# A change to a kernel

A Trainium2 kernel in Tile. Each change is traced through the code before it is run; then its result is given, and at the end why.

## The reference

~~~python
import jax, jax.numpy as jnp
from jax import lax
import numpy as np
D_MODEL = 1024
BATCH = 1
SEQ = 1024
DEPTH = 1
N_HEADS = 8
HEAD_DIM = 64
ATTN_WIDTH = N_HEADS * HEAD_DIM
IDX_HEADS = 8
IDX_DIM = 64
TOPK_MAX = 256
Q_BLOCK = 128
POOL_WINDOWS = (2, 4, 8, 16)
POOL_GROUPS = len(POOL_WINDOWS)
POOL_GROUP_DIM = 128
POOL_WIDTH = POOL_GROUPS * POOL_GROUP_DIM
D_FF = 2816
ROPE_THETA = 10000.0
EPS = 1e-6
SPLITS = (ATTN_WIDTH, HEAD_DIM, HEAD_DIM, IDX_HEADS * IDX_DIM, IDX_DIM, IDX_HEADS,
          POOL_WIDTH, D_MODEL, D_MODEL)
D_IN = sum(SPLITS)
SPLIT_POINTS = [int(c) for c in np.cumsum(SPLITS)[:-1]]
kernel_name = "hybrid_dsa_pool_macaron_block"
def rms_norm(x, g):
    xf = x.astype(jnp.float32)
    y = xf * lax.rsqrt(jnp.mean(xf * xf, axis=-1, keepdims=True) + EPS)
    return (y * g.astype(jnp.float32)).astype(x.dtype)
def rope_tables(positions, dim):
    inv_freq = ROPE_THETA ** (-jnp.arange(0, dim, 2, dtype=jnp.float32) / dim)
    ang = positions.astype(jnp.float32)[..., None] * inv_freq
    return jnp.cos(ang), jnp.sin(ang)
def apply_rope(x, cos, sin):
    xf = x.astype(jnp.float32)
    half = xf.shape[-1] // 2
    x1, x2 = xf[..., :half], xf[..., half:]
    return jnp.concatenate([x1 * cos - x2 * sin, x2 * cos + x1 * sin], axis=-1).astype(x.dtype)
def swiglu(h, w1, w3, w2):
    return (jax.nn.silu(h @ w1) * (h @ w3)) @ w2
def dsa_attention(q, k, v, qi, ki, wi, topk):
    B, S = q.shape[0], q.shape[1]
    n_blocks = S // Q_BLOCK
    scale = HEAD_DIM ** -0.5
    idx_scale = (IDX_DIM ** -0.5) * (IDX_HEADS ** -0.5)
    key_pos = jnp.arange(S)
    gather = jax.vmap(lambda t, i: t[i])
    def block(bi):
        start = bi * Q_BLOCK
        qb = lax.dynamic_slice_in_dim(q, start, Q_BLOCK, axis=1)
        qib = lax.dynamic_slice_in_dim(qi, start, Q_BLOCK, axis=1)
        wib = lax.dynamic_slice_in_dim(wi, start, Q_BLOCK, axis=1)
        qpos = start + jnp.arange(Q_BLOCK)
        causal = key_pos[None, :] <= qpos[:, None]
        dots = jnp.einsum('bqhd,bsd->bqhs', qib, ki).astype(jnp.float32)
        score = jnp.einsum('bqhs,bqh->bqs', jax.nn.relu(dots), wib.astype(jnp.float32)) * idx_scale
        score = jnp.where(causal[None], score, -jnp.inf)
        _, sel = lax.top_k(score, topk)
        valid = sel <= qpos[None, :, None]
        ks = gather(k, sel)
        vs = gather(v, sel)
        logits = jnp.einsum('bqhd,bqkd->bqhk', qb, ks).astype(jnp.float32) * scale
        logits = jnp.where(valid[:, :, None, :], logits, -jnp.inf)
        p = jax.nn.softmax(logits, axis=-1).astype(v.dtype)
        return jnp.einsum('bqhk,bqkd->bqhd', p, vs)
    out = lax.map(block, jnp.arange(n_blocks))
    return out.transpose(1, 0, 2, 3, 4).reshape(B, S, N_HEADS * HEAD_DIM)
def multiscale_pool(u, w, b, scale):
    B, S = u.shape[0], u.shape[1]
    ug = u.reshape(B, S, POOL_GROUPS, POOL_GROUP_DIM)
    count_base = jnp.arange(1, S + 1, dtype=jnp.float32)[None, :, None]
    outs = []
    for g, win in enumerate(POOL_WINDOWS):
        xg = ug[:, :, g].astype(jnp.float32)
        c = jnp.cumsum(xg, axis=1)
        lag = jnp.pad(c[:, :-win], ((0, 0), (win, 0), (0, 0)))
        mean = (c - lag) / jnp.minimum(count_base, float(win))
        outs.append(mean - xg)
    pooled = jnp.stack(outs, axis=2).astype(u.dtype)
    mixed = jnp.einsum('bsgc,gcd->bsgd', pooled, w) + b
    return mixed.reshape(B, S, POOL_WIDTH) * scale
def setup_inputs(seed: int = 0) -> dict:
    key = jax.random.key(seed)
    ks = jax.random.split(key, 24)
    L = DEPTH
    f32 = jnp.float32
    def nrm(k, shape, fan_in):
        return jax.random.normal(k, shape, f32) * (fan_in ** -0.5)
    def gain(k, shape):
        return 1.0 + 0.02 * jax.random.normal(k, shape, f32)
    return {
        "x": jax.random.normal(ks[0], (BATCH, SEQ, D_MODEL), f32),
        "positions": jnp.broadcast_to(jnp.arange(SEQ, dtype=jnp.int32), (BATCH, SEQ)),
        "ffn1_norm": gain(ks[1], (L, D_MODEL)),
        "ffn1_w1": nrm(ks[2], (L, D_MODEL, D_FF), D_MODEL),
        "ffn1_w3": nrm(ks[3], (L, D_MODEL, D_FF), D_MODEL),
        "ffn1_w2": nrm(ks[4], (L, D_FF, D_MODEL), D_FF),
        "mix_norm": gain(ks[5], (L, D_MODEL)),
        "w_in": nrm(ks[6], (L, D_MODEL, D_IN), D_MODEL),
        "q_norm": gain(ks[7], (L, HEAD_DIM)),
        "k_norm": gain(ks[8], (L, HEAD_DIM)),
        "pool_w": nrm(ks[9], (L, POOL_GROUPS, POOL_GROUP_DIM, POOL_GROUP_DIM), POOL_GROUP_DIM),
        "pool_b": 0.02 * jax.random.normal(ks[10], (L, POOL_GROUPS, POOL_GROUP_DIM), f32),
        "pool_scale": gain(ks[11], (L, POOL_WIDTH)),
        "proj_attn": nrm(ks[12], (L, ATTN_WIDTH, D_MODEL), ATTN_WIDTH),
        "proj_pool": nrm(ks[13], (L, POOL_WIDTH, D_MODEL), POOL_WIDTH),
        "w_out": nrm(ks[14], (L, D_MODEL, D_MODEL), D_MODEL),
        "ffn2_norm": gain(ks[15], (L, D_MODEL)),
        "ffn2_w1": nrm(ks[16], (L, D_MODEL, D_FF), D_MODEL),
        "ffn2_w3": nrm(ks[17], (L, D_MODEL, D_FF), D_MODEL),
        "ffn2_w2": nrm(ks[18], (L, D_FF, D_MODEL), D_FF),
    }
def reference(x, positions, ffn1_norm, ffn1_w1, ffn1_w3, ffn1_w2, mix_norm, w_in, q_norm, k_norm,
              pool_w, pool_b, pool_scale, proj_attn, proj_pool, w_out,
              ffn2_norm, ffn2_w1, ffn2_w3, ffn2_w2):
    B, S = x.shape[0], x.shape[1]
    topk = min(TOPK_MAX, S // 4)
    cos, sin = rope_tables(positions, HEAD_DIM)
    cos_h, sin_h = cos[:, :, None, :], sin[:, :, None, :]
    for l in range(DEPTH):
        x = x + 0.5 * swiglu(rms_norm(x, ffn1_norm[l]), ffn1_w1[l], ffn1_w3[l], ffn1_w2[l])
        h = rms_norm(x, mix_norm[l])
        z = h @ w_in[l]
        q, k, v, qi, ki, wi, u, g_attn, g_pool = jnp.split(z, SPLIT_POINTS, axis=-1)
        q = apply_rope(rms_norm(q.reshape(B, S, N_HEADS, HEAD_DIM), q_norm[l]), cos_h, sin_h)
        k = apply_rope(rms_norm(k, k_norm[l]), cos, sin)
        qi = apply_rope(qi.reshape(B, S, IDX_HEADS, IDX_DIM), cos_h, sin_h)
        ki = apply_rope(ki, cos, sin)
        y_attn = dsa_attention(q, k, v, qi, ki, wi, topk)
        y_pool = multiscale_pool(u, pool_w[l], pool_b[l], pool_scale[l])
        merged = (jax.nn.sigmoid(g_attn) * (y_attn @ proj_attn[l])
                  + jax.nn.sigmoid(g_pool) * (y_pool @ proj_pool[l]))
        x = x + merged @ w_out[l]
        x = x + 0.5 * swiglu(rms_norm(x, ffn2_norm[l]), ffn2_w1[l], ffn2_w3[l], ffn2_w2[l])
    return x
_drawn_inputs = setup_inputs
def setup_inputs(seed=0):
    import zlib
    import numpy as np
    out = dict(_drawn_inputs(seed))
    spreads = {}
    factors = {'ffn1_norm': 5.604,
     'mix_norm': 4.856,
     'q_norm': 8.0,
     'k_norm': 8.0,
     'pool_b': 5.43,
     'pool_scale': 6.535,
     'ffn2_norm': 7.906}
    for name, (base, spread) in spreads.items():
        noise = np.random.default_rng([zlib.crc32(name.encode()), seed]).standard_normal(out[name].shape)
        drawn = base * np.exp(spread * noise) if base else spread * noise
        out[name] = __import__('jax').numpy.asarray(drawn.astype(out[name].dtype))
    for name, factor in factors.items():
        out[name] = (out[name] * factor).astype(out[name].dtype)
    return out
~~~

## The kernel

This version passes the check below. Parts that the changes do not touch are left out, as marked.

~~~python
import concourse.bass as bass
import concourse.tile as tile
from concourse import mybir
from concourse.masks import make_identity
# ... lines 5 to 10 stand in the diff
S = 1024
D = 1024
FF = 2816
NB = S // 128
ND = D // 128
NF = FF // 128
NPAIR = NF // 2
H = 8
HD = 64
TOPK = 256
C_Q, C_K, C_V, C_QI, C_KI, C_WI, C_U, C_GA, C_GP = 0, 512, 576, 640, 1152, 1216, 1224, 1736, 2760
WINDOWS = (2, 4, 8, 16)
# ... lines 23 to 29 stand in the diff
            0.0749894231557846, 0.05623413249850273, 0.04216964915394783, 0.03162277489900589,
            0.023713737726211548, 0.017782794311642647, 0.013335213996469975, 0.009999999776482582,
# ... lines 32 to 38 left out
for _i in range(4):
    _sh = 127 - 12 * (_i + 1)
    _q = _rest >> _sh
    TWO_PI_PIECES.append(float(_q) * 2.0 ** (_lead - 12 * (_i + 1)))
    _rest -= _q << _sh
# ... lines 44 to 50 stand in the diff
        self.i, self.out = ins, out
        self.pe_t = self.dv_t = 0.0
        self.bg = None
# ... lines 54 to 66 left out
    def f(self, kib, *shape):
        return self.cut(self.fa, self.F_END, kib, shape)
    def r(self, kib, *shape):
        return self.cut(self.ra, self.R_END, kib, shape)
# ... lines 71 to 77 left out
        self.nc.tensor.matmul(out, rr(lhsT), rr(rhs), start=start, stop=stop)
        self.pe_t += max(108.0, rhs.free_size() * 0.4219)
    def tp(self, out, in_):
        self.nc.tensor.transpose(out, in_, self.ident)
        self.pe_t += 109.0
    def dve(self, n, fn, *a, **k):
        self.pump()
        self.dv_t = max(self.dv_t, self.pe_t) + 80.0 + 1.06 * n
        fn(*a, **k)
    def pump(self):
        while self.bg is not None and self.dv_t < self.pe_t:
            self.bg_step()
# ... lines 90 to 95 left out
    def split(self, hi, lo, src, lo_on="dve"):
        nc = self.nc
        nc.scalar.copy(rr(hi), src)
        if lo_on == "dve":
            self.dve(src.free_size(), nc.vector.tensor_tensor, rr(lo), src, hi, op=OP.subtract)
        else:
            nc.gpsimd.tensor_tensor(rr(lo), src, hi, op=OP.subtract)
    def rsqrt(self, y, v, t):
# ... lines 104 to 110 stand in the diff
            V.tensor_tensor(y, y, t, op=OP.mult)
        self.dv_t += 900
    def constants(self):
# ... lines 114 to 117 left out
        self.st = self.f(4.5, 128)
        self.cols = self.f(5.0, 128)
# ... lines 120 to 125 stand in the diff
        for j in range(16):
            nc.gpsimd.memset(self.cnt[:, j:j + 1], float(j + 1))
        nc.vector.reciprocal(self.cnt, self.cnt)
    def small_inputs(self):
# ... lines 130 to 133 left out
        nc.scalar.dma_start(pos.bitcast(I32)[0:8, :], self.i["positions"][0].rearrange("(b p) -> b p", p=128))
# ... lines 135 to 142 left out
    def rope_tables(self):
        nc = self.nc
        V = nc.vector
# ... lines 146 to 148 left out
        V.tensor_scalar(k, ang, 0.15915494309189535, ROUND, op0=OP.mult, op1=OP.add)
# ... lines 150 to 152 left out
        V.tensor_tensor(k, k, kh, op=OP.subtract)
        p = TWO_PI_PIECES
        for q, c in ((kh, p[0]), (kh, p[1]), (k, p[0]), (kh, p[2]), (k, p[1]), (kh, p[3]), (k, p[2]), (k, p[3])):
            V.scalar_tensor_tensor(ang, q, -c, ang, op0=OP.mult, op1=OP.add)
        V.tensor_scalar(ang, ang, 3.1415925, -3.1415925, op0=OP.min, op1=OP.max)
        V.scalar_tensor_tensor(k, ang, -1.0, ang, op0=OP.mult, op1=OP.max)
        V.tensor_scalar(k, k, -1.0, 1.5707963267948966, op0=OP.mult, op1=OP.add)
        A = nc.scalar
        A.activation(self.sin[:, :, 32:64], ang, AF.Sin)
# ... lines 162 to 180 stand in the diff
        tt = t.rearrange("p a (c n) -> p (a c) n", n=128)
        for c in range(ND):
            self.tp(tt[:, c], hnat[:, c * 128:(c + 1) * 128])
        hi, lo = (self.H[:, j, :, b * 128:(b + 1) * 128] for j in range(2))
        nc.scalar.copy(rr(hi), tt)
        self.dve(1024, nc.vector.tensor_tensor, rr(lo), tt, hi, op=OP.subtract)
    def gain_row(self, dst, src):
        self.nc.scalar.dma_start(dst, src.to_broadcast([128, D]))
    def wide(self, z, whi, wlo, src, n, cols=((0, 512), (512, 1024))):
        zf = z.rearrange("p a n -> p (a n)")
        for c in range(n):
            for j, (w, s) in enumerate(((whi, 0), (whi, 1), (wlo, 0))):
                for a, b in cols:
                    self.mm(zf[:, a:b], w[:, c], src(s, c)[:, a:b], start=(c == 0 and j == 0),
                            stop=(c == n - 1 and j == 2))
# ... lines 196 to 208 left out
    def ffn(self, w1, w3, w2, begin, start, hooks, last):
        nc = self.nc
        raw = [self.f(o, 8, 256) for o in (38, 46)]
        w2raw = self.f(54, 2, 1024)
        spl = [self.r(o, 2, 8, 128) for o in (64, 72, 80, 88)]
        w2s = [self.r(o, 2, 1024) for o in (96, 104)]
        at = [self.r(o, 2, 1024) for o in (112, 120, 128)]
# ... lines 216 to 237 left out
        def finish(f, z1, z3):
            a = at[f % 3]
            nc.scalar.activation(tmp, z1.rearrange("p a n -> p (a n)"), AF.Silu)
            self.dve(1024, nc.vector.tensor_tensor, tmp, z3.rearrange("p a n -> p (a n)"), tmp, op=OP.mult)
            self.split(a[:, 0], a[:, 1], tmp)
# ... lines 243 to 245 left out
        for p in range(NPAIR):
            for f in range(2):
                u = 4 * p + 2 * f
# ... lines 249 to 261 stand in the diff
                    load2(0)
                    split13(3)
                else:
                    self.wide(z1, spl[u % 4][:, 0], spl[u % 4][:, 1], self.h, ND)
                    split13(u + 3)
                    hooks(u)
                    self.wide(z3, spl[(u + 1) % 4][:, 0], spl[(u + 1) % 4][:, 1], self.h, ND)
                finish(2 * p + f, z1, z3)
# ... lines 270 to 280 left out
    def rope(self, out, x, n, b, t1, t2):
        P = self.nc.gpsimd
# ... lines 283 to 285 left out
        P.tensor_tensor(t1, x, c, op=OP.mult)
        P.tensor_tensor(t2[:, :, 0:32], x[:, :, 32:64], s0, op=OP.mult)
        P.tensor_tensor(t2[:, :, 32:64], x[:, :, 0:32], s1, op=OP.mult)
        P.tensor_tensor(out, t1, t2, op=OP.add)
    def narrow(self, b, parts, n, which=(0, 1)):
        t = self.ps()
        for c in range(ND):
            h = [self.H[:, s, c, b * 128:(b + 1) * 128] for s in range(2)]
            for j, (s, w) in enumerate(((0, 0), (0, 1), (1, 0))):
                for k in which:
                    self.mm(t[:, k, 0:n], h[s], parts[k][w](c), start=(c == 0 and j == 0), stop=(c == ND - 1 and j == 2))
        return t
    def ab_places(self):
        self.abraw = [self.fa[:, 38 * 256 + k * 2336:38 * 256 + (k + 1) * 2336].rearrange("p (c e) -> p c e", e=292)
# ... lines 300 to 302 left out
        b0 = self.ra[:, o + 3 * 2336:o + 3 * 2336 + 1168].rearrange("p (c e) -> p c e", e=292)
        b1 = self.r(120, 4, 292)
# ... lines 305 to 317 stand in the diff
        i, f, r = self.i, self.f, self.r
        winv = i["w_in"][0].rearrange("(c p) e -> p c e", p=128)
        flat = lambda t: t.rearrange("p a n -> p (a n)")
        zab = [f(26.5, 584), f(29, 584)]
# ... lines 322 to 326 left out
        Ss, o = {}, 6.0
        for b in range(2, NB):
# ... lines 329 to 341 stand in the diff
        def split_unit(u):
            if u < 20:
                k = u % 2
                s = ring[u % 3]
                self.split(s[:, 0], s[:, 1], raws[(u // 2) % 2][:, :, k * 128:(k + 1) * 128], "pool")
                if k == 1:
                    load_pair(u // 2 + 2)
        def unit(u):
            z = self.ps()
            s = ring[u % 3]
            self.wide(z, s[:, 0], s[:, 1], self.h, ND)
# ... lines 353 to 365 stand in the diff
            self.rope(rt1[:, 0:n], z3, n, b, rt1[:, 0:n], rt2[:, 0:n])
            if b >= 2:
                A.copy(rr(qn[:, 0:8, 0]), rt1[:, 0:8])
                self.dve(512, V.tensor_tensor, qn[:, 0:8, 1], rt1[:, 0:8], qn[:, 0:8, 0], op=OP.subtract)
            kk = rt1[:, n - 1:n].to_broadcast([128, 2, 64])
            A.copy(rr(qn[:, 8]), kk)
            self.dve(128, V.tensor_tensor, qn[:, 9], kk, qn[:, 8], op=OP.subtract)
        def idx_turn(b):
            if b >= 2:
                t = self.ps().rearrange("p a (c n) -> p (a c) n", n=128)
                for h in range(8):
                    self.tp(t[:, h], flat(qn[:, h]))
                A.copy(rr(qiS[b % 2]), t)
            t = self.ps()
            for j in range(2):
                self.tp(t[:, 0, j * 128:(j + 1) * 128], flat(qn[:, 8 + j]))
            A.copy(rr(kiS[:, :, b * 128:(b + 1) * 128]), t[:, 0, 0:256].rearrange("p (a n) -> p a n", a=2))
        def idx_scores(b):
            L = (b + 1) * 128
            sc = Ss[b]
            for h in range(8):
                t = self.ps()
                for j in range(2):
                    for n in range(0, L, 512):
                        w = min(512, L - n)
                        self.mm(t[:, n // 512, 0:w], qiS[b % 2][:, h], kiS[:, j, n:n + w], start=(j == 0), stop=(j == 1))
                rb = rbuf[h % 2][:, 0:L]
                A.activation(rb, flat(t)[:, 0:L], AF.Relu)
                w = self.wi[:, b * 8 + h:b * 8 + h + 1]
                if h == 0:
# ... lines 396 to 452 stand in the diff
                dst = pt[k % 2]
                P.tensor_tensor(dst[:, m:], src[:, m:], src[:, :S - m], op=OP.add)
                A.copy(dst[:, 0:m], src[:, 0:m])
                src, m, k = dst, 2 * m, k + 1
            dst = pt[k % 2]
            self.dve(w, V.tensor_tensor, src[:, 0:w], src[:, 0:w], self.cnt[:, 0:w], op=OP.mult)
# ... lines 459 to 468 stand in the diff
            self.split(ypool[g][:, 0], ypool[g][:, 1], y, "pool")
# ... lines 470 to 490 stand in the diff
            k = e % 2
            self.split(pp[:, 0], pp[:, 1], ppraw[:, :, k * 128:k * 128 + 128], "pool")
            if k == 1:
# ... lines 494 to 528 stand in the diff
            z = zcd[b % 2]
            y, t1, t2 = sets[b % 2]
            A.copy(z.rearrange("p (a n) -> p a n", a=2), t[:, :, 0:320])
            z3 = z[:, 0:576].rearrange("p (h d) -> p h d", d=64)
            A.activation(t1, z3, AF.Square)
            ss, yv, tv = (self.st[:, 72 + 9 * j:81 + 9 * j] for j in range(3))
            self.dve(576, V.tensor_reduce, ss, t1, op=OP.add, axis=AX.X)
            V.tensor_scalar(ss, ss, 1.0 / HD, EPS, op0=OP.mult, op1=OP.add)
            self.rsqrt(yv, ss, tv)
            self.dve(576, V.tensor_tensor, y, z3, yv.unsqueeze(2).to_broadcast([128, 9, 64]), op=OP.mult)
# ... lines 539 to 570 stand in the diff
            if e < 8:
# ... lines 572 to 579 stand in the diff
            A.copy(rr(qS[b % 2]), t)
        def logits(s):
            b, h = divmod(s, 8)
            L = (b + 1) * 128
# ... lines 584 to 587 left out
            for j in range(2):
                for n in range(0, L, 512):
                    w = min(512, L - n)
                    self.mm(t[:, n // 512, 0:w], qS[b % 2][:, h], kS[:, j, n:n + w], start=(j == 0), stop=(j == 1))
            p = lbuf[s % 4][:, 0:L]
# ... lines 593 to 602 stand in the diff
            b, h = divmod(s, 8)
            p = lbuf[s % 4]
            dst = pT[(s // 2) % 2]
            t = self.ps().rearrange("p a (c n) -> p (a c) n", n=128)
            for c in range(b + 1):
                self.tp(t[:, c], p[:, c * 128:(c + 1) * 128])
            hi, lo = (dst[:, j, 0:b + 1, h % 2] for j in range(2))
            A.copy(rr(hi), t[:, 0:b + 1])
            self.dve((b + 1) * 128, V.tensor_tensor, rr(lo), t[:, 0:b + 1], hi, op=OP.subtract)
        def mixv(s):
            b, h = divmod(s, 8)
            src = pT[(s // 2) % 2]
            o = self.ps()[:, 0, 0:256]
            for c in range(b + 1):
                for j in range(2):
                    self.mm(o, flat(vS[:, c]), flat(src[:, j, c]), start=(c == 0 and j == 0), stop=(c == b and j == 1))
            hp = h // 2
            for k in range(2):
                rows = slice(64 * k, 64 * k + 64)
                A.copy(ybot[rows], o[64:128, 128 * k:128 * k + 128])
                self.dve(128, V.tensor_tensor, ybuf[rows, hp], o[0:64, 128 * k:128 * k + 128], ybot[rows], op=OP.add)
# ... lines 624 to 635 stand in the diff
                mixv(s - 3)
            if s in (40, 44):
                split_pa((s - 40) // 4)
        self.bg = None
# ... lines 640 to 678 left out
    def run(self):
        tc, nc, i = self.tc, self.nc, self.i
        with tc.tile_pool(name="arena", bufs=1) as pool, \
                tc.tile_pool(name="acc", bufs=1, space=bass.MemoryType.PSUM) as pp, \
                tc.tile_pool(name="spill", bufs=1, space=bass.MemoryType.DRAM) as dr:
# ... lines 684 to 686 left out
            self.d_x = dr.tile([8, 128, 1024], F32, name="d_x")
            self.d_pool = dr.tile([8, 128, 1024], F32, name="d_pool")
            self.d_gate = dr.tile([8, 128, 1024], F32, name="d_gate")
            self.X = self.f(6, 8, 1024)
            self.H = self.r(0, 2, 8, 1024)
            xv = i["x"][0].rearrange("(b p) d -> b p d", p=128)
# ... lines 693 to 701 stand in the diff
                self.gain_row(gain, i["ffn1_norm"])
                load13(0, 0)
                for b in range(2, 4):
                    nc.sync.dma_start(self.X[:, b], xv[b])
                load13(0, 1)
# ... lines 707 to 740 stand in the diff
                load13(0, 1)
                self.gain_row(gain, i["ffn2_norm"])
                for b in range(NB):
# ... lines 744 to 757 stand in the diff
_INS = ["x", "positions", "ffn1_norm", "ffn1_w1", "ffn1_w3", "ffn1_w2", "mix_norm", "w_in", "q_norm", "k_norm",
        "pool_w", "pool_b", "pool_scale", "proj_attn", "proj_pool", "w_out", "ffn2_norm", "ffn2_w1", "ffn2_w3",
        "ffn2_w2"]
def kernel(**inputs):
    import numpy as _np
    import concourse.bacc as _bacc
    from concourse.bass_utils import run_bass_kernel_spmd as _run
# ... lines 765 to 775 left out
~~~

## The check

Each version is built for the chip and then run in the instruction-level simulator with its race detector on. The run must end, and the outputs must be finite and agree with the reference within bounds. A version can fail by a data race, a semaphore race, a deadlock, NaN or inf, wrong values, a read of memory that it has not written, or a refusal by the build. The simulator fills memory that was never written with NaN and refuses most reads of bytes that still belong to an earlier tile. Tile gives a tile its slot at its first write; tiles of one tag take their slots in the order in which the code first writes them, while other ready work may be reordered; a deadlock over slots is found when the kernel is built. The race detector takes semaphore waits and drains, with what follows from them, as order. Queue order serves between TensorE's matmuls and transposes, except in the row-tile case below; on another engine it does not order a compute instruction's write after an earlier compute instruction's read, whatever the distance. It also counts as data races, when nothing orders them, two engines on one PSUM bank and 32-partition quadrant, reads included; two matmuls from different row tiles of one tiling mode into one bank and quadrant; and two Pool instructions in which different Q7 cores both read or both write the same 16 partitions, the cores being counted from each operand's start partition. A wait on an engine's compute instruction covers its earlier compute instructions. Most reads of SBUF or PSUM bytes last written under another tensor's name are refused, padding included.

## Change 1, to the kernel above

~~~diff
--- before.py
+++ after.py
@@ -5,6 +5,7 @@
 F32 = mybir.dt.float32
 F32R = mybir.dt.float32r
 I32 = mybir.dt.int32
+F16 = mybir.dt.float16
 AF = mybir.ActivationFunctionType
 OP = mybir.AluOpType
 AX = mybir.AxisListType
@@ -23,7 +24,6 @@
 EPS = 1e-6
 IDX_SCALE = (64.0 ** -0.5) * (8.0 ** -0.5)
 BIG = 1e30
-TAKEN = -3e38
 ROUND = 12582912.0
 INV_FREQ = [1.0, 0.7498942017555237, 0.5623413324356079, 0.4216965138912201, 0.3162277638912201,
             0.23713737726211548, 0.17782793939113617, 0.1333521455526352, 0.10000000149011612,
@@ -44,7 +44,7 @@
 def rr(ap):
     return ap.bitcast(F32R)
 class Block:
-    F_END = 70
+    F_END = 71
     R_END = 136
     def __init__(self, tc, ins, out):
         self.tc, self.nc = tc, tc.nc
@@ -104,7 +104,7 @@
         V = self.nc.vector
         V.tensor_scalar(t.bitcast(I32), v.bitcast(I32), 1, None, op0=OP.logical_shift_right)
         V.tensor_scalar(y.bitcast(I32), t.bitcast(I32), -1.0, float(0x5F3759DF), op0=OP.mult, op1=OP.add)
-        for _ in range(4):
+        for _ in range(3):
             V.tensor_tensor(t, y, y, op=OP.mult)
             V.tensor_tensor(t, t, v, op=OP.mult)
             V.tensor_scalar(t, t, -0.5, 1.5, op0=OP.mult, op1=OP.add)
@@ -120,6 +120,7 @@
         self.inv = self.f(5.5, 32)
         self.cnt = self.f(5.625, 16)
         self.wi = self.f(5.6875, 64)
+        self.state = self.f(70, 256)
         make_identity(nc, self.ident)
         for j, v in enumerate(INV_FREQ):
             nc.gpsimd.memset(self.inv[:, j:j + 1], v)
@@ -162,19 +163,24 @@
         A.activation(self.cos[:, :, 0:32], k, AF.Sin)
         A.copy(self.cos[:, :, 32:64], self.cos[:, :, 0:32])
         A.mul(self.sin[:, :, 0:32], self.sin[:, :, 32:64], -1.0)
-    def norm_front(self, b, gain, hnat):
+    def norm_square(self, b, hnat):
+        self.nc.scalar.activation(hnat, self.X[:, b], AF.Square, accum_out=self.st[:, b:b + 1])
+    def norm_stats(self, b, n):
+        ss, y, t = (self.st[:, 8 * j + b:8 * j + b + n] for j in range(3))
+        self.dve(0, self.nc.vector.tensor_scalar, ss, ss, 1.0 / D, EPS, op0=OP.mult, op1=OP.add)
+        self.rsqrt(y, ss, t)
+    def norm_scale(self, b, gain, hnat, both=True):
         nc = self.nc
-        x = self.X[:, b]
-        o = 4 * b
-        ss, y, t = (self.st[:, o + j:o + j + 1] for j in range(3))
-        nc.scalar.activation(hnat, x, AF.Square, accum_out=ss)
-        self.dve(0, nc.vector.tensor_scalar, ss, ss, 1.0 / D, EPS, op0=OP.mult, op1=OP.add)
-        self.rsqrt(y, ss, t)
-        if b % 2:
+        x, y = self.X[:, b], self.st[:, 8 + b:9 + b]
+        if both and b % 2:
             nc.scalar.activation(hnat, x, AF.Copy, scale=y)
             nc.gpsimd.tensor_tensor(hnat, hnat, gain, op=OP.mult)
         else:
             self.dve(1024, nc.vector.scalar_tensor_tensor, hnat, x, y, gain, op0=OP.mult, op1=OP.mult)
+    def norm_front(self, b, gain, hnat):
+        self.norm_square(b, hnat)
+        self.norm_stats(b, 1)
+        self.norm_scale(b, gain, hnat)
     def norm_back(self, b, hnat):
         nc = self.nc
         t = self.ps()
@@ -249,13 +255,17 @@
                 z1, z3 = self.ps(), self.ps()
                 if u == 0:
                     self.open = ((self.nps - 1) % 4, (self.nps - 2) % 4)
+                    def quarter(z, k, q):
+                        self.wide(z, spl[k][:, 0], spl[k][:, 1], self.h, ND, ((q * 256, q * 256 + 256),))
                     for q in range(4):
                         start(q)
-                        cols = ((q * 256, q * 256 + 256),)
-                        self.wide(z1, spl[0][:, 0], spl[0][:, 1], self.h, ND, cols)
+                        quarter(z1, 0, q)
                         if q == 0:
                             split13(1)
-                        self.wide(z3, spl[1][:, 0], spl[1][:, 1], self.h, ND, cols)
+                        if q == 1:
+                            quarter(z3, 1, 0)
+                        if q >= 1:
+                            quarter(z3, 1, q)
                         if q == 2:
                             split13(2)
                     self.open = ()
@@ -305,13 +315,17 @@
         self.ab_tiles = (t, b0, b1)
         whole = lambda x: lambda c: x[:, c]
         self.ab = [[whole(t[0]), whole(t[1])], [whole(t[2]), lambda c: b0[:, c] if c < 4 else b1[:, c - 4]]]
-    def ab_split(self):
+    def ab_split(self, step):
         t, b0, b1 = self.ab_tiles
-        nc = self.nc
-        self.split(t[0], t[1], self.abraw[0], "pool")
-        nc.scalar.copy(rr(t[2]), self.abraw[1])
-        nc.gpsimd.tensor_tensor(rr(b0), self.abraw[1][:, 0:4], t[2][:, 0:4], op=OP.subtract)
-        nc.gpsimd.tensor_tensor(rr(b1), self.abraw[1][:, 4:8], t[2][:, 4:8], op=OP.subtract)
+        nc, raw = self.nc, self.abraw
+        if step == 0:
+            nc.scalar.copy(rr(t[0]), raw[0])
+        elif step == 1:
+            nc.gpsimd.tensor_tensor(rr(t[1]), raw[0], t[0], op=OP.subtract)
+        else:
+            nc.scalar.copy(rr(t[2]), raw[1])
+            nc.gpsimd.tensor_tensor(rr(b0), raw[1][:, 0:4], t[2][:, 0:4], op=OP.subtract)
+            nc.gpsimd.tensor_tensor(rr(b1), raw[1][:, 4:8], t[2][:, 4:8], op=OP.subtract)
     def mix(self, nback):
         nc = self.nc
         A, V, P = nc.scalar, nc.vector, nc.gpsimd
@@ -329,13 +343,13 @@
             Ss[b] = f(o, (b + 1) * 128)
             o += 0.5 * (b + 1)
         Wk = f(22.5, 1024)
-        m8 = self.st[:, 64:72]
         tri = f(37, 256)
-        pwraw = f(34, 4, 128)
+        pwraw = f(34.5, 4, 128)
         raws = [f(38, 8, 256), f(46, 8, 256)]
         ring = [r(o, 2, 8, 128) for o in (112, 64, 72)]
-        cols20 = [C_U + 128 * g for g in range(4)] + [C_GP + 128 * e for e in range(8)] + \
-                 [C_GA + 128 * e for e in range(8)]
+        tile_of = lambda c, a, n: [c + 128 * e for e in range(a, a + n)]
+        cols20 = tile_of(C_U, 0, 2) + tile_of(C_GA, 0, 2) + tile_of(C_U, 2, 2) + tile_of(C_GA, 2, 2) + \
+            tile_of(C_GP, 0, 8) + tile_of(C_GA, 4, 4)
         def load_pair(j):
             if j < 10:
                 nc.sync.dma_start(raws[j % 2], winv[:, :, cols20[2 * j]:cols20[2 * j] + 256])
@@ -353,13 +367,15 @@
             return flat(z)
         def idx_cols(b):
             return self.narrow(b, self.ab, 292, which=(0, 1) if b >= 2 else (1,))
-        def idx_front(b, t):
+        def idx_take(b, t):
             z = zab[b % 2]
             if b >= 2:
                 A.copy(z.rearrange("p (a n) -> p a n", a=2), t[:, :, 0:292])
                 A.activation(self.wi[:, b * 8:b * 8 + 8], z[:, 576:584], AF.Copy, scale=IDX_SCALE)
             else:
                 A.copy(z[:, 292:584], t[:, 1, 0:292])
+        def idx_front(b):
+            z = zab[b % 2]
             h0 = 0 if b >= 2 else 8
             n = 9 - h0
             z3 = z[:, h0 * 64:576].rearrange("p (h d) -> p h d", d=64)
@@ -396,57 +412,98 @@
                     self.dve(L, V.tensor_scalar, sc, rb, w, None, op0=OP.mult)
                 else:
                     self.dve(L, V.scalar_tensor_tensor, sc, rb, w, sc, op0=OP.mult, op1=OP.add)
-            self.dve(128, V.tensor_tensor, sc[:, b * 128:L], sc[:, b * 128:L], tri[:, 128:256], op=OP.add)
+            self.dve(128, V.tensor_tensor, sc[:, b * 128:L], sc[:, b * 128:L], tri[:, 128:256], op=OP.subtract)
         done = set()
+        junk = [Wk[:, 0:512].bitcast(F16), Wk[:, 512:1024].bitcast(F16)]
+        groups = ((7, 6, 2), (5, 4, 3))
+        st = self.state
+        def cells(j, g):
+            return st[:, 6 * j + 3 * g:6 * j + 3 * g + 3]
         def topk():
+            key, flip, cand, cnt, acc, val, up = (lambda g, j=j: cells(j, g) for j in range(7))
+            c0 = st[:, 48:51]
+            cost = lambda b: 80 + 1.1 * 128 * (b + 1)
+            one = lambda t, k: t[:, k:k + 1]
+            n_of = lambda b: (b + 1) * 128
+            def count(g, thr, op):
+                for k, b in enumerate(groups[g]):
+                    V.tensor_scalar(junk[0][:, 0:n_of(b)], Ss[b], one(thr, k) if thr is not None else 0.0, None, op0=op,
+                                    op1=OP.add, accum_out=one(cnt(g), k))
+                    yield cost(b)
+            for g in range(2):
+                for k, b in enumerate(groups[g]):
+                    V.memset(one(c0, k), 2.0 * TOPK - 0.5 - n_of(groups[0][k]))
+                V.memset(key(g).bitcast(I32), 0)
+                yield from count(g, None, OP.is_ge)
+                V.tensor_scalar(acc(g).bitcast(I32), cnt(g), TOPK - 0.5, None, op0=OP.is_lt)
+                V.tensor_scalar(flip(g).bitcast(I32), acc(g).bitcast(I32), 31, 31, op0=OP.logical_shift_left,
+                                op1=OP.arith_shift_right)
+            V.tensor_scalar(up(0).bitcast(I32), flip(0).bitcast(I32), -2147483648, None, op0=OP.bitwise_xor)
+            yield 600
+            def take(g, bit):
+                if g == 0:
+                    V.tensor_tensor(acc(g).bitcast(I32), cnt(g), c0, op=OP.is_ge)
+                else:
+                    V.tensor_scalar(acc(g).bitcast(I32), cnt(g), TOPK - 0.5, None, op0=OP.is_ge)
+                V.tensor_scalar(acc(g).bitcast(I32), acc(g).bitcast(I32), bit, None, op0=OP.logical_shift_left)
+                V.tensor_tensor(key(g).bitcast(I32), key(g).bitcast(I32), acc(g).bitcast(I32), op=OP.bitwise_or)
+            def candidate(g, bit):
+                V.tensor_scalar(cand(g).bitcast(I32), key(g).bitcast(I32), 1 << bit, None, op0=OP.bitwise_or)
+                V.tensor_tensor(cand(g).bitcast(I32), cand(g).bitcast(I32), (up(0) if g == 0 else flip(1)).bitcast(I32),
+                                op=OP.bitwise_xor)
+            for bit in range(30, -2, -1):
+                if bit < 30:
+                    take(0, bit + 1)
+                if bit < 0:
+                    break
+                candidate(0, bit)
+                for k, b in enumerate(groups[0]):
+                    A.activation(junk[1][:, 0:n_of(b)], Ss[b], AF.Sign, bias=one(cand(0), k), accum_out=one(cnt(0), k))
+                candidate(1, bit)
+                yield 400
+                yield from count(1, cand(1), OP.is_ge)
+                take(1, bit)
+                yield 200
+            for g in range(2):
+                V.tensor_tensor(val(g).bitcast(I32), key(g).bitcast(I32), flip(g).bitcast(I32), op=OP.bitwise_xor)
+            yield from count(0, val(0), OP.is_gt)
+            V.scalar_tensor_tensor(up(0), val(0), -1.0, val(0), op0=OP.mult, op1=OP.max)
+            V.scalar_tensor_tensor(up(0), up(0), 1.2 * 2.0 ** -24, val(0), op0=OP.mult, op1=OP.add)
+            V.tensor_scalar(acc(0).bitcast(I32), cnt(0), TOPK - 0.5, None, op0=OP.is_ge)
+            V.copy_predicated(val(0), acc(0).bitcast(I32), up(0))
+            yield 300
+            for g in (0, 1):
+                yield from count(g, val(g), OP.is_gt)
+                V.tensor_scalar(cnt(g), cnt(g), -1.0, float(TOPK), op0=OP.mult, op1=OP.add)
             for b in range(2, NB):
-                L = (b + 1) * 128
-                sc, wk = Ss[b], Wk[:, 0:L]
-                for k in range(TOPK // 8):
-                    src = sc if k == 0 else wk
-                    V.max(m8, src)
-                    yield 80 + 1.06 * L
-                    V.match_replace(out=wk, in_to_replace=m8, in_values=src, imm_value=TAKEN)
-                    yield 80 + 1.06 * L
-                V.tensor_tensor(sc, wk, sc, op=OP.is_equal)
-                yield 80 + 1.06 * L
-                V.tensor_scalar(sc, sc, -BIG, None, op0=OP.mult)
+                g = 0 if b in groups[0] else 1
+                k = groups[g].index(b)
+                n = n_of(b)
+                sc, eq, cum = Ss[b], junk[0][:, 0:n], junk[1][:, 0:n]
+                v = one(val(g), k)
+                V.tensor_scalar(eq, sc, v, None, op0=OP.is_equal)
+                yield cost(b)
+                V.tensor_tensor_scan(cum, eq, eq, 0.0, op0=OP.add, op1=OP.bypass)
+                yield cost(b)
+                V.scalar_tensor_tensor(cum, cum, one(cnt(g), k), eq, op0=OP.is_gt, op1=OP.mult)
+                yield cost(b)
+                V.scalar_tensor_tensor(sc, sc, v, cum, op0=OP.is_lt, op1=OP.max)
+                A.mul(sc, sc, BIG)
                 done.add(b)
-                yield 80 + 0.6 * L
-        load_pair(0)
-        nc.sync.dma_start(pwraw, i["pool_w"][0].rearrange("g c d -> c g d"))
-        for b in range(NB):
-            nback(b)
-            t = idx_cols(b)
-            if b >= 1:
-                idx_turn(b - 1)
-            idx_front(b, t)
-            if b == 1:
-                P.memset(tri, 0.0)
-                P.affine_select(tri[:, 128:256], tri[:, 128:256], pattern=[[-1, 128]], compare_op=OP.is_ge,
-                                fill=-BIG, base=0, channel_multiplier=1)
-            if b >= 3:
-                idx_scores(b - 1)
-            if b == 6:
-                split_unit(0)
-                load_pair(1)
-        idx_turn(NB - 1)
-        split_unit(1)
-        idx_scores(NB - 1)
-        self.bg = topk()
+                yield cost(b)
         u32 = [f(54, 1024), f(58, 1024)]
         pt = [f(62, 1024), f(66, 1024)]
-        pooled = r(80, 2, 1024)
+        pooled = [r(80, 2, 1024), r(120, 2, 1024)]
         pws = r(128, 2, 4, 128)
         ypool = [r(o, 2, 1024) for o in (88, 96, 104, 120)]
-        ppraw = f(26.5, 4, 256)
+        ppraw = f(58, 4, 256)
         pps = [r(132, 2, 4, 128), r(128, 2, 4, 128)]
         ppv = i["proj_pool"][0].rearrange("(c p) e -> p c e", p=128)
+        sg = f(54, 1024)
         stage = pt
-        self.split(pws[:, 0], pws[:, 1], pwraw, "pool")
-        def window(g, z):
+        early = [f(26.5, 1024), f(30.5, 1024)]
+        def window(g):
             u = u32[g % 2]
-            A.copy(u, z)
             w = WINDOWS[g]
             m, k, src = 1, 0, u
             while m < w:
@@ -459,10 +516,10 @@
             self.dve(1024, V.scalar_tensor_tensor, dst[:, w:], src[:, w:], 1.0 / w, u[:, w:], op0=OP.mult,
                      op1=OP.subtract)
             self.dve(w, V.tensor_tensor, dst[:, 0:w], src[:, 0:w], u[:, 0:w], op=OP.subtract)
-            self.split(pooled[:, 0], pooled[:, 1], dst, "pool")
+            self.split(pooled[g % 2][:, 0], pooled[g % 2][:, 1], dst, "pool")
         def pool_out(g):
             z = self.ps()
-            self.wide(z, pws[:, 0, g:g + 1], pws[:, 1, g:g + 1], lambda s, c: pooled[:, s], 1)
+            self.wide(z, pws[:, 0, g:g + 1], pws[:, 1, g:g + 1], lambda s, c: pooled[g % 2][:, s], 1)
             y = u32[g % 2]
             self.dve(1024, V.tensor_scalar, y, flat(z), self.pool_b[:, g:g + 1], self.pool_s[:, g:g + 1], op0=OP.add,
                      op1=OP.mult)
@@ -470,21 +527,61 @@
         def load_pp(j):
             if j < 4:
                 nc.sync.dma_start(ppraw, ppv[:, :, j * 256:(j + 1) * 256])
+        def gate_out(e, z, buf):
+            A.activation(buf, z, AF.Sigmoid)
+            nc.scalar.dma_start(self.d_gate[e], buf)
+            self.pump()
+        load_pair(0)
+        nc.sync.dma_start(pwraw, i["pool_w"][0].rearrange("g c d -> c g d"))
+        for b in range(NB):
+            t = idx_cols(b)
+            idx_take(b, t)
+            nback(b)
+            if b >= 4:
+                idx_scores(b - 2)
+            if b >= 1:
+                idx_turn(b - 1)
+            idx_front(b)
+            if b == 1:
+                P.memset(tri, 0.0)
+                P.affine_select(tri[:, 128:256], tri[:, 128:256], pattern=[[-1, 128]], compare_op=OP.is_ge,
+                                fill=BIG, base=0, channel_multiplier=1)
+            if b == 6:
+                split_unit(0)
+                load_pair(1)
+        split_unit(1)
+        idx_scores(NB - 2)
+        idx_turn(NB - 1)
+        A.copy(u32[0], unit(0))
+        split_unit(2)
+        idx_scores(NB - 1)
+        self.split(pws[:, 0], pws[:, 1], pwraw, "pool")
+        window(0)
+        self.bg = topk()
+        def next_unit(u):
+            z = unit(u)
+            split_unit(u + 2)
+            return z
+        A.copy(u32[1], next_unit(1))
+        window(1)
+        gate_out(0, next_unit(2), early[0])
+        gate_out(1, next_unit(3), early[1])
+        pool_out(0)
+        A.copy(u32[0], next_unit(4))
+        window(2)
+        pool_out(1)
+        A.copy(u32[1], next_unit(5))
+        window(3)
+        gate_out(2, next_unit(6), early[0])
+        pool_out(2)
+        gate_out(3, next_unit(7), early[1])
+        pool_out(3)
         load_pp(0)
-        for g in range(4):
-            z = unit(g)
-            split_unit(g + 2)
-            if g > 0:
-                pool_out(g - 1)
-            window(g, z)
+        rawCD = [f(26.5, 8, 320), f(38, 8, 320)]
+        cd = [[r(80, 8, 320), r(90, 8, 320)], [r(100, 8, 320), r(120, 8, 320)]]
         held = None
         for e in range(8):
-            z = unit(4 + e)
-            split_unit(6 + e)
-            if e == 0:
-                pool_out(3)
-            s = u32[e % 2]
-            A.activation(s, z, AF.Sigmoid)
+            A.activation(sg, next_unit(8 + e), AF.Sigmoid)
             if held is not None:
                 nc.scalar.dma_start(self.d_pool[held], stage[held % 2])
             pp = pps[e % 2]
@@ -494,35 +591,29 @@
                 load_pp(e // 2 + 1)
             z2 = self.ps()
             self.wide(z2, pp[:, 0], pp[:, 1], lambda s, c: ypool[c][:, s], 4)
-            self.dve(1024, V.tensor_tensor, stage[e % 2], flat(z2), s, op=OP.mult)
+            self.dve(1024, V.tensor_tensor, stage[e % 2], flat(z2), sg, op=OP.mult)
             held = e
-        rawCD = [f(26.5, 8, 320), f(52, 8, 320)]
-        cd = [[r(80, 8, 320), r(90, 8, 320)], [r(100, 8, 320), r(120, 8, 320)]]
-        for e in range(8):
-            z = unit(12 + e)
-            split_unit(14 + e)
-            A.activation(stage[e % 2], z, AF.Sigmoid) if e > 0 else None
-            if e == 0:
+            if e == 4:
+                nc.sync.dma_start(rawCD[0], winv[:, :, 0:320])
+        for e in range(4, 8):
+            z = next_unit(12 + e)
+            if e == 4:
                 nc.scalar.dma_start(self.d_pool[held], stage[held % 2])
-                A.activation(stage[0], z, AF.Sigmoid)
-                nc.sync.dma_start(rawCD[0], winv[:, :, 0:320])
-            nc.scalar.dma_start(self.d_gate[e], stage[e % 2])
-            if e == 3:
                 self.split(cd[0][0], cd[0][1], rawCD[0], "pool")
+            gate_out(e, z, stage[e % 2])
             if e == 5:
                 nc.sync.dma_start(rawCD[1], winv[:, :, 320:640])
             if e == 6:
                 self.split(cd[1][0], cd[1][1], rawCD[1], "pool")
-            self.pump()
         cdp = [[(lambda x: lambda c: x[:, c])(x) for x in p] for p in cd]
         qnat = f(38, 8, 8, 64)
         kS = r(64, 2, 1024)
         vS = r(72, 8, 2, 64)
         zcd = [f(54, 640), f(56.5, 640)]
         sets = [tuple(f(59.25 + 2.25 * j, 9, 64) for j in range(3)), tuple(f(26.5 + 2.25 * j, 9, 64) for j in range(3))]
-        khl = f(66, 2, 2, 64)
-        gq = f(67, 64)
-        gk = f(67.25, 64)
+        khl = [f(68, 2, 2, 64), f(69, 2, 2, 64)]
+        gq = f(67.25, 64)
+        gk = f(67.5, 64)
         nc.sync.dma_start(gq, i["q_norm"].to_broadcast([128, 64]))
         nc.sync.dma_start(gk, i["k_norm"].to_broadcast([128, 64]))
         def qkv_front(b, t):
@@ -539,32 +630,32 @@
             self.dve(512, V.tensor_tensor, y[:, 0:8], y[:, 0:8], gq.unsqueeze(1).to_broadcast([128, 8, 64]), op=OP.mult)
             self.dve(64, V.tensor_tensor, y[:, 8], y[:, 8], gk, op=OP.mult)
             self.rope(t1, y, 9, b, t1, t2)
-            A.copy(qnat[:, b], t1[:, 0:8])
+            A.mul(qnat[:, b], t1[:, 0:8], -0.125)
             kk = t1[:, 8:9].to_broadcast([128, 2, 64])
-            A.copy(rr(khl[:, 0]), kk)
-            P.tensor_tensor(khl[:, 1], kk, khl[:, 0], op=OP.subtract)
+            kb = khl[b % 2]
+            A.copy(rr(kb[:, 0]), kk)
+            P.tensor_tensor(kb[:, 1], kk, kb[:, 0], op=OP.subtract)
             self.split(vS[:, b, 0], vS[:, b, 1], z[:, 576:640], "pool")
         def qkv_turn(b):
             t = self.ps()
             for j in range(2):
-                self.tp(t[:, 0, j * 128:(j + 1) * 128], flat(khl[:, j]))
+                self.tp(t[:, 0, j * 128:(j + 1) * 128], flat(khl[b % 2][:, j]))
             A.copy(rr(kS[:, :, b * 128:(b + 1) * 128]), t[:, 0, 0:256].rearrange("p (a n) -> p a n", a=2))
         for b in range(NB):
             t = self.narrow(b, cdp, 320)
-            if b > 0:
-                qkv_turn(b - 1)
+            if b > 1:
+                qkv_turn(b - 2)
             qkv_front(b, t)
             self.pump()
-        qkv_turn(NB - 1)
         yT = r(0, 2, 4, 1024)
         pT = [r(32, 2, 8, 2, 128), r(48, 2, 8, 2, 128)]
-        lbuf = [f(54 + 4 * j, 1024) for j in range(4)]
+        lbuf = [f(o, 1024) for o in (58, 62, 54, 66)]
         qS = [r(76, 8, 128), r(80, 8, 128)]
-        qhl = f(26.5, 8, 2, 64)
+        qhl = f(33, 8, 2, 64)
         ybuf = f(30.5, 4, 128)
         ybot = f(32.5, 128)
         pav = i["proj_attn"][0].rearrange("(c p) e -> p c e", p=128)
-        paraw = [f(33, 4, 256), f(62, 4, 256), f(66, 4, 256), f(62, 4, 256)]
+        paraw = [f(26.5, 4, 256), f(62, 4, 256), f(66, 4, 256), f(62, 4, 256)]
         pas = [r(o, 2, 4, 128) for o in (84, 88, 92)]
         nc.sync.dma_start(paraw[0], pav[:, :, 0:256])
         def split_pa(e):
@@ -572,8 +663,9 @@
                 p = pas[e % 3]
                 k = e % 2
                 self.split(p[:, 0], p[:, 1], paraw[e // 2][:, :, k * 128:k * 128 + 128], "pool")
+        def q_split(b):
+            self.split(qhl[:, :, 0], qhl[:, :, 1], qnat[:, b], "pool")
         def q_turn(b):
-            self.split(qhl[:, :, 0], qhl[:, :, 1], qnat[:, b], "pool")
             t = self.ps().rearrange("p a (c n) -> p (a c) n", n=128)
             for h in range(8):
                 self.tp(t[:, h], flat(qhl[:, h]))
@@ -593,10 +685,9 @@
             o = 100 + 4 * (s % 4)
             mx, sm = self.st[:, o:o + 1], self.st[:, o + 1:o + 2]
             bias = Ss[b] if b >= 2 else tri[:, 128 * (1 - b):256]
-            self.dve(L, V.tensor_tensor_reduce, out=p, in0=flat(t)[:, 0:L], in1=bias, op0=OP.add, op1=OP.max, scale=1.0,
-                     scalar=-3e38, accum_out=mx)
-            V.tensor_scalar(mx, mx, -0.125, None, op0=OP.mult)
-            A.activation(p, p, AF.Exp, bias=mx, scale=0.125, accum_out=sm)
+            self.dve(L, V.tensor_tensor_reduce, out=p, in0=flat(t)[:, 0:L], in1=bias, op0=OP.add, op1=OP.min, scale=1.0,
+                     scalar=3e38, accum_out=mx)
+            A.activation(p, p, AF.Exp, bias=mx, scale=-1.0, accum_out=sm)
             V.reciprocal(sm, sm)
             P.tensor_scalar(p, p, sm, 1.0, op0=OP.mult, op1=OP.mult)
         def turn(s):
@@ -624,12 +715,19 @@
             if hp == 3:
                 self.split(yT[:, 0, :, b * 128:(b + 1) * 128], yT[:, 1, :, b * 128:(b + 1) * 128], ybuf, "pool")
         steps = NB * H
+        q_split(0)
         q_turn(0)
+        qkv_turn(NB - 2)
         for s in range(steps + 4):
             if s < steps:
-                if s % 8 == 4 and s // 8 + 1 < NB:
-                    q_turn(s // 8 + 1)
+                if s // 8 + 1 < NB:
+                    if s % 8 == 0:
+                        q_split(s // 8 + 1)
+                    if s % 8 == 4:
+                        q_turn(s // 8 + 1)
                 logits(s)
+            if s == 2:
+                qkv_turn(NB - 1)
             if 2 <= s < steps + 2:
                 turn(s - 2)
             if s >= 4 and s % 2 == 0:
@@ -693,9 +791,41 @@
             ov = self.out[0].rearrange("(b p) d -> b p d", p=128)
             winv = i["w_in"][0].rearrange("(c p) e -> p c e", p=128)
             gain = self.f(66, 1024)
-            hn = [self.f(54, 1024), self.f(58, 1024)]
-            hm = [self.f(56.25, 1024), self.f(62, 1024)]
+            hn = [self.f(o, 1024) for o in (54, 58, 62)]
+            hm = [self.f(o, 1024) for o in (38, 42, 62)]
             self.ab_places()
+            def pair(b, h):
+                self.norm_square(b, h[b % 3])
+                self.norm_square(b + 1, h[b % 3])
+                self.norm_stats(b, 2)
+                self.norm_scale(b, gain, h[b % 3])
+            def odd(b, h):
+                self.norm_scale(b, gain, h[b % 3])
+            def back(b, h):
+                self.norm_back(b, h[b % 3])
+            def after_sum(b, h):
+                if b == 1:
+                    pair(0, h)
+                    odd(1, h)
+                if b == 3:
+                    pair(2, h)
+                if b == 4:
+                    back(0, h)
+                    back(1, h)
+                    odd(3, h)
+                if b == 5:
+                    pair(4, h)
+                if b == 6:
+                    back(2, h)
+                    back(3, h)
+                    odd(5, h)
+                if b == 7:
+                    pair(6, h)
+            def after_all(k, h):
+                back(2 * k, h)
+                back(2 * k + 1, h)
+                if k == 2:
+                    odd(7, h)
             def begin1(load13, split13):
                 for b in range(2):
                     nc.sync.dma_start(self.X[:, b], xv[b])
@@ -707,34 +837,42 @@
                 for b in range(4, 8):
                     nc.sync.dma_start(self.X[:, b], xv[b])
                 self.constants()
-                self.norm_front(0, gain, hn[0])
-                self.norm_front(1, gain, hn[1])
+                pair(0, hn)
+                odd(1, hn)
                 split13(0)
+                pair(2, hn)
             def start1(q):
-                for b in (2 * q, 2 * q + 1):
-                    self.norm_back(b, hn[b % 2])
-                    if b + 2 < NB:
-                        self.norm_front(b + 2, gain, hn[b % 2])
+                back(2 * q, hn)
+                back(2 * q + 1, hn)
+                if q < 3:
+                    odd(2 * q + 3, hn)
+                if q < 2:
+                    pair(2 * q + 4, hn)
             def hooks1(u, *a):
                 if u == 2:
                     self.small_inputs()
                 if u == 4:
                     self.rope_tables()
+                if u == 4 * NPAIR - 4:
+                    nc.sync.dma_start(self.abraw[0], winv[:, :, 640:932])
+                if u == 4 * NPAIR - 3:
+                    self.ab_split(0)
                 if u == "down" and a[0] == NPAIR - 1:
-                    nc.sync.dma_start(self.abraw[0], winv[:, :, 640:932])
                     nc.sync.dma_start(self.abraw[1], winv[:, :, 932:1224])
                     self.gain_row(gain, i["mix_norm"])
+                if u == 4 * NPAIR - 2:
+                    self.ab_split(1)
+                if u == 4 * NPAIR - 1:
+                    self.ab_split(2)
             def last1(b):
-                if b == 0:
-                    self.ab_split()
-                self.norm_front(b, gain, hm[b % 2])
-                nc.scalar.dma_start(self.d_x[b], self.X[:, b])
-                if b >= 1:
-                    self.norm_back(b - 1, hm[(b - 1) % 2])
+                after_sum(b, hm)
+                if b % 2:
+                    for k in (b - 1, b):
+                        nc.scalar.dma_start(self.d_x[k], self.X[:, k])
             self.ffn(i["ffn1_w1"][0], i["ffn1_w3"][0], i["ffn1_w2"][0], begin1, start1, hooks1, last1)
             def nback(b):
-                if b == 1:
-                    self.norm_back(7, hm[1])
+                if b in (0, 2):
+                    after_all(2 + b // 2, hm)
             last_down = self.mix(nback)
             def begin2(load13, split13):
                 load13(0, 0)
@@ -744,14 +882,10 @@
                     last_down(b)
                     if b == 0:
                         split13(0)
-                    self.norm_front(b, gain, hn[b % 2])
-                    if 1 <= b < 6:
-                        self.norm_back(b - 1, hn[(b - 1) % 2])
-                    if b >= 6:
-                        self.norm_back(b - 1, hn[(b - 1) % 2])
+                    after_sum(b, hn)
             def start2(q):
-                if q == 1:
-                    self.norm_back(7, hn[1])
+                if q in (1, 3):
+                    after_all(2 + q // 2, hn)
             def last2(b):
                 nc.sync.dma_start(ov[b], self.X[:, b])
             self.ffn(i["ffn2_w1"][0], i["ffn2_w3"][0], i["ffn2_w2"][0], begin2, start2, lambda *a: None, last2)
~~~

### Trace

1. Hunks in order.
- Header: adds `F16`, drops `TAKEN`, `F_END` 70 to 71.
- `rsqrt`: four Newton rounds become three.
- `self.state = self.f(70, 256)`: new 1 KiB region, 70 to 71.
- Norms: `norm_front` is divided into `norm_square`, `norm_stats`, `norm_scale`; `st` is laid out as 8j+b.
- `ffn`, u == 0: z3 quarter 0 moves behind z1 quarter 1.
- `ab_split(step)`: three steps, called from the hooks.
- `mix`: `pwraw` to 34.5, new column order, `idx_take` parted from `idx_front`, `tri` sign reversed.
- `topk`: bitwise threshold search with fp16 `junk`, `state` cells and a scan for ties.
- Pool and gate: two `pooled` buffers, `early`, `sg`, `ppraw` at 58, `rawCD[1]` at 38, `khl` doubled.
- Attention: q scaled by -0.125, min instead of max, `q_split` separate, `qkv_turn` later.
- `run`: `hn` and `hm` hold three buffers each; `pair`, `odd`, `back`, `after_sum`, `after_all`; in `mix`, `load_pair(0)` stands before the block loop.

2. Does `F_END = 71` hold the new state cells? `f(70, 256)` is 256 fp32, which is 1 KiB, 70 to 71. The cells reach 6*6+3+3 = 42, and c0 sits at 48 to 51. `gain` is `f(66, 1024)`, 66 to 70. No overlap; closed by the 256-element extent.

3. The u == 0 quarters. q=0 does z1[0]; q=1 does z1[1], z3[0], z3[1]; q=2 and q=3 do one each. Each `quarter` runs c=0..7 with `start` at c=0, j=0, and ends before the next quarter opens in that bank. A later start clears the whole bank's bits, but not its data (the Trainium skill, PSUM page), and quarter 0 is already complete. Closed.

4. Three-buffer rotation with `h[b % 3]`. In `begin2`: b=1 puts block 0 in h0 and 1 in h1; b=3 puts 2 in h2; b=4 drains 0 and 1 and puts 3 in h0; b=5 puts 4 in h1; b=6 drains 2 (h2) and 3 (h0) and puts 5 in h2; b=7 puts 6 in h0. `after_all(2)` drains 4 (h1) and 5 (h2) and puts 7 in h1; `after_all(3)` drains 6 and 7. The junk square of block b+1 goes into h[b % 3] before the scale rewrites it. `start2(1)` and `start2(3)` deliver blocks 4 to 7 before quarters 2 and 3 read them. The rotation closes as long as nobody else writes those bytes between.

5. `ab_split` inside the last pair. With NPAIR = 11, hook 40 comes after `split13(43)`, so the raw weights at 38 to 54 have been consumed before `abraw[0]` lands there. Hook 42 follows the z1 `wide` on `spl[2]`. The callers of hook 41, hook 43 and "down" are left out, so whether `abraw[1]` is loaded before step 2 is undecided here. No finding rests on it.

6. The same rotation under `last1`, with `hm` at 38, 42 and 62. After `last1(7)` the undrained contents are block 4 in hm[1] (42 to 46), block 5 in hm[2] (62 to 66) and block 6 in hm[0] (38 to 42). Block 7 is not yet scaled: `odd(7, h)` runs only in `after_all(2)`, and it reads `self.X[:, 7]`. The drain is in `nback`: `if b in (0, 2): after_all(2 + b // 2, hm)`, called from within `mix`.

7. Who writes 38 to 46 between `last1(7)` and `nback(0)`? In `mix`, `raws = [f(38, 8, 256), f(46, 8, 256)]`; raws[0] is 2048 fp32, 8 KiB, 38 to 46. The new code issues `load_pair(0)` before `for b in range(NB)`, and `load_pair(0)` is `nc.sync.dma_start(raws[0], winv[...])`, a full overwrite of all 8 KiB. It covers hm[0] and hm[1] exactly. Only then does the loop reach `nback(0)`, where `back(4)` transposes hm[1], and `nback(2)`, where `back(6)` transposes hm[0].

8. Does a different placement in `f` save it? `f` calls `self.cut(self.fa, self.F_END, kib, shape)`, whose body is left out. `self.abraw` is written directly as `self.fa[:, 38 * 256 + ...]`, and `X` is `f(6, 8, 1024)`, 32 KiB ending where raws begins. Both fit a plain offset in KiB. Whatever the base, `f(38, ...)` in `hm` and `f(38, ...)` in `raws` share a start, so the overlap stands.

9. Would Tile put the DMA after the transposes? Tile orders accesses in the order in which they are traced: the DMA write is traced first and the transposes after it, so they wait for the DMA and read w_in columns. No race arises, because the order is enforced. The memory is the same arena tile under the same name, so no stale-tile refusal arises either. H blocks 4 and 6 become transposed slices of w_in instead of normalized activations.

10. Second collision: `X[:, 7]` lies at 6 + 28 = 34 to 38. `pwraw = f(34.5, 4, 128)` is 2 KiB, 34.5 to 36.5, and its DMA also precedes the loop. `odd(7)` in `nback(0)` therefore scales a block of which half has been replaced by pool_w. Block 7 of H is wrong too. `odd(7)` also writes hm[1] at 42 to 46, over half of raws[0], so `split_unit(0)` and `split_unit(1)` read corrupted weights. The residual in `d_x` was stored in `last1` and is intact.

11. Are the results finite? The w_in and pool_w values are small and finite, the affected norm factor comes from `st` and is computed before, and softmax subtracts its extremum. The q and k norms carry EPS. Nothing forces inf or NaN; the tokens of blocks 4, 6 and 7 get wrong h, and keys and pooled values from them spread to others.

12. Remaining places. `topk`: the fp16 `junk` holds 0/1, signs and counts up to 1024, all exact, and every `accum_out` goes to fp32 cells. Group 0 counts with Sign: the sum equals 2*count minus n, and activation lengths differ by block, which c0 takes up as 2*256 - 0.5 - n. Bitwise immediates such as -2147483648 and `copy_predicated` are the main place where a build check might object; the Trainium skill says bit-vector mode takes raw 32-bit immediates (the page on DVE scalar operands), and no printed line shows a refusal.
Attention: logits are negated by q * -0.125, the mask is +BIG, min gives the row extremum, and exp(-p + mx) is the same softmax. `A.mul(sc, sc, BIG)` agrees with it. Closed.
`qkv_turn(NB - 1)` comes at s == 2, before block 7's keys are needed at s = 56. Closed.

13. Weighing. The overwrite of hm[0] and hm[1] by `load_pair(0)`, and of X[:, 7] by the `pwraw` DMA, is certain on every schedule and falls early in `mix`. It is ordered, within written memory, and finite. The less certain alternatives are a build refusal in the new bitwise or scan instructions and the unprinted hook order. The forecast is finite but wrong outputs.

Verdict before the run: it gives wrong values (chance of passing: 6 in 100).

### Result

The version gave wrong values.

~~~text
output 0 (1, 1024, 1024): relative error 2.505e+01 (under 2e-2 is asked for); farthest at (0, 253, 352): -4574.2158203125 for 18.373432159423828
~~~

## Trying a fix

Steps 7 and 10 found it. Token 253 is in block 1, outside blocks 4, 6 and 7; `odd(7)`'s activations in half of `raws[0]`, split as `C_U` weights, inflate `u` for every token, fitting -4574 for 18.37. Both loads must follow `nback(2)`.

~~~diff
--- before.py
+++ after.py
@@ -532,6 +532,4 @@
             nc.scalar.dma_start(self.d_gate[e], buf)
             self.pump()
-        load_pair(0)
-        nc.sync.dma_start(pwraw, i["pool_w"][0].rearrange("g c d -> c g d"))
         for b in range(NB):
             t = idx_cols(b)
@@ -547,4 +545,7 @@
                 P.affine_select(tri[:, 128:256], tri[:, 128:256], pattern=[[-1, 128]], compare_op=OP.is_ge,
                                 fill=BIG, base=0, channel_multiplier=1)
+            if b == 2:
+                load_pair(0)
+                nc.sync.dma_start(pwraw, i["pool_w"][0].rearrange("g c d -> c g d"))
             if b == 6:
                 split_unit(0)
~~~

At b == 2 `nback(2)` has drained `hm[0]` and `hm[1]`, and `odd(7)` has read `X[:, 7]`, so both loads land on dead bytes. They still precede `split_unit(0)` at b == 6 and the split of `pwraw`. The remaining risk is a second fault that the wrong values hid, in the new `topk` or in a left-out buffer near `hn[2]` or `pwraw`; the printed counts and places agree, so passing is expected. Chance of passing: 82 in 100.

The patched version passed the check.

The run confirms that ordering both loads after `nback(2)` clears the wrong values; the patched version was not run on a chip. Neither move was tested alone. "Both loads must follow `nback(2)`" is too strong: `pwraw` overlaps only `X[:, 7]`, whose last reader, `odd(7, h)`, runs in `nback(0)`, so `pwraw` could follow that call. The patch cures the fault.

## Why change 1 failed

The deciding rule is the code's own address overlap and trace order: Tile keeps the order in which accesses to the same bytes are traced, so a load traced before a buffer's last reader replaces what that reader should see.

In the kernel before the change the loads stood in the same place, but `hm` lay at 56.25 and 62, and `X[:, 7]` was consumed in `last1(7)`. A chip would compute the same wrong values, because the accesses are ordered, not racing.

The trace in hindsight. Steps 6, 7 and 10 decided it, with the right cause. Step 11's spread from blocks 4, 6 and 7 cannot explain an error in block 1, because keys and pool windows look back only; step 10's corrupted weights can, since they serve every token. The result settles step 12's doubt about a build refusal and step 11's about NaN: the build accepted the new instructions and the output reported is finite. The patched version, which differs from the failing one only in the two moved loads, also answers step 5's doubt over the left-out hook callers as far as the check goes. Step 8 rested on the left-out `cut`, and the repair supports its reading. Step 12's "the sum equals 2*count minus n" holds only where no score equals the candidate, since `AF.Sign` adds 0 for such a score. That had no part in the failure.

To carry over. When a change moves scratch buffers to new offsets and defers their last reads into a later phase, list every write of that phase that is traced before those reads, prefetches included, and compare its byte range with each buffer not yet drained, including inputs still to be read.
